# A change to a kernel

A Trainium2 kernel in raw Bass. Each change is traced through the code before it is run; then its result is given, and at the end why.

## The inputs

From the reference program:

~~~python
D_MODEL = 1024
BATCH = 1
SEQ = 512
DEPTH = 2
N_MIXERS = 2
HEAD_DIM = 64
V_DIM = 2 * HEAD_DIM
N_HEADS = D_MODEL // V_DIM
QK_WIDTH = N_HEADS * 2 * HEAD_DIM
V_WIDTH = N_HEADS * V_DIM
ROT_DIM = HEAD_DIM // 4
ROPE_THETA = 500000.0
Q_BLOCK = 128
CONV_WIDTH = 3
CONV_DIM = D_MODEL
D_FF = 4 * D_MODEL
EPS = 1e-6
N_ATTN = (DEPTH + 1) // 2
N_CONV = DEPTH // 2
N_A_LAYERS = DEPTH // 2
N_B_LAYERS = DEPTH - N_A_LAYERS
DN_ALPHA = (2 * DEPTH) ** 0.25
DN_BETA = (8 * DEPTH) ** -0.25
SSD_EXPAND = 2
SSD_D_INNER = SSD_EXPAND * D_MODEL
SSD_HEAD_DIM = 64
SSD_N_HEADS = SSD_D_INNER // SSD_HEAD_DIM
SSD_N_GROUPS = 8
SSD_HEADS_PER_GROUP = SSD_N_HEADS // SSD_N_GROUPS
SSD_D_STATE = 128
SSD_CONV = 4
SSD_CHUNK = 128
SSD_GN = SSD_N_GROUPS * SSD_D_STATE
SSD_CONV_DIM = SSD_D_INNER + 2 * SSD_GN
SSD_IN_DIM = 2 * SSD_D_INNER + 2 * SSD_GN + SSD_N_HEADS
SSD_DT_MIN = 0.001
SSD_DT_MAX = 0.1
MLA_N_HEADS = D_MODEL // 128
MLA_Q_RANK = 384
MLA_KV_RANK = 256
MLA_NOPE = 128
def setup_inputs(seed=0):
    out = dict(first_inputs(seed))
    for name, value in second_inputs(seed + 1).items():
        if name != "x":
            out[name + "_2"] = value
    return out
def setup_inputs(seed=0):
    import zlib
    import numpy as np
    out = dict(_drawn_inputs(seed))
    spreads = {}
    factors = {'attn_lambda_q2': 8.0,
     'norm_mlp_post': 3.092,
     'ssd_conv_b_2': 8.0,
     'ssd_D_2': 8.0,
     'ssd_norm_g_2': 8.0,
     'kv_norm_g_2': 8.0,
     'kv_up_k_2': 3.083,
     'q_down_proj_2': 2.676,
     'q_norm_g_2': 8.0,
     'q_up_proj_2': 2.731,
     'ffn_conv_b_2': 6.678}
    for name, (base, spread) in spreads.items():
        noise = np.random.default_rng([zlib.crc32(name.encode()), seed]).standard_normal(out[name].shape)
        drawn = base * np.exp(spread * noise) if base else spread * noise
        out[name] = __import__('jax').numpy.asarray(drawn.astype(out[name].dtype))
    for name, factor in factors.items():
        out[name] = (out[name] * factor).astype(out[name].dtype)
    return out
~~~

## The kernel

This version passes the check below. Parts that the changes do not touch are left out, as marked.

~~~python
import math
from contextlib import ExitStack, contextmanager
import numpy as np
import concourse.bass as bass
from concourse import mybir
F32 = mybir.dt.float32
F32R = mybir.dt.float32r
I32 = mybir.dt.int32
ACT = mybir.ActivationFunctionType
ALU = mybir.AluOpType
AX_X = mybir.AxisListType.X
P = 128
T = 512
TB = T // P
D = 1024
DT_ = D // P
HEADS = 8
NEG = -float(2 ** 100)
SEED = 8
# ... lines 20 to 26 left out
EPS = 1e-6
# ... lines 28 to 32 left out
SSD_H = 32
HPG = 4
PD = 64
# ... lines 36 to 44 left out
TRI_W = (512, 512, 256)
# ... lines 46 to 61 left out
class Stage:
    def __init__(self, name, iters, slabs, ring):
        self.name, self.iters, self.slabs, self.ring = name, iters, slabs, ring
        self.first = None
# ... lines 66 to 68 left out
    def end(self):
        return self.first + len(self.slabs) * self.iters
class Slab:
    def __init__(self, slot, k, width, source, use, freed):
        self.slot, self.k, self.width, self.source, self.use, self.freed = slot, k, width, source, use, freed
def loop(eng, n, start=0):
    return range(start, n)
SECTIONS = ("attention", "mlp 0", "conv", "mlp 1", "ssd", "ffn 0", "mla", "ffn 1")
def program(nc, a, out, sections=SECTIONS):
    ctx = ExitStack()
    V, NV = vector_columns()
    C, NC = constant_columns()
# ... lines 81 to 88 left out
    hh = sb("hh", [P, DT_, T], F32R)
    hl = sb("hl", [P, DT_, T], F32R)
# ... lines 91 to 97 left out
    tmp = sb("tmp", [P, 6, T])
# ... lines 99 to 102 left out
    ps = ctx.enter_context(nc.psum_tensor("ps", [P, 8, T], F32))
    ident, ones = con[:, C["ident"]:C["ident"] + P], con[:, C["ones"]:C["ones"] + P]
# ... lines 105 to 112 left out
    gather = cb[:, 2, :]
    r_two, r_four, r_sum = fac[:, 0:4], fac[:, 4:8], fac[:, 8:12]
    lam2 = sm[:, 61:63]
    def new(name):
        return ctx.enter_context(nc.semaphore(name))
    class s:
        landed = [new(f"landed{k}") for k in range(RING)]
        hi_done = new("hi_done")
# ... lines 121 to 126 stand in the diff
        bank_free = new("bank_free")
        const_in = new("const_in")
        x_in = new("x_in")
        const_r = new("const_r")
        stat_in = new("stat_in")
        stat_used = new("stat_used")
# ... lines 133 to 141 left out
        acc_done = new("acc_done")
        out_done = new("out_done")
        squared = new("squared")
        hid_hi = new("hid_hi")
        hid_lo = new("hid_lo")
        conv_read = new("conv_read")
# ... lines 148 to 188 left out
        ot_lo = new("ot_lo")
# ... lines 190 to 200 left out
        decay_done = new("decay_done")
# ... lines 202 to 204 left out
        w_lo = new("w_lo")
# ... lines 206 to 216 left out
        sc_conv = new("sc_conv")
# ... lines 218 to 230 left out
        z_silu = new("z_silu")
# ... lines 232 to 236 left out
        m_out_lo = new("m_out_lo")
# ... lines 238 to 341 left out
    for st in stream:
        st.first = len(slabs)
# ... lines 344 to 360 left out
    class Split:
        def __init__(self):
            self.hi_next = self.lo_next = 0
        def hi(self, act, end):
            while self.hi_next < min(end, len(slabs)):
# ... lines 366 to 370 left out
        def lo(self, pool, end):
            while self.lo_next < min(end, len(slabs)):
# ... lines 373 to 385 left out
    def lo_stage(pool, st):
        split.lo(pool, st.end + lead(st))
    def wait_product(eng, st, pos, i):
        eng.wait_ge(s.multiplied, st.at(pos, i) + 1)
# ... lines 390 to 393 left out
    def multiply(pe, st, pos, i, po, xh, xl, x0, col0=0, m=P, first=True, last=True, signal=True, ready=None):
        slab = slabs[st.at(pos, i)]
        slot, k, width = slab.slot, slab.k, slab.width
        pe.wait_ge(s.lo_done, st.at(pos, i) + 1)
        for j in range(k):
            if ready:
                ready(j)
            c = j * width + col0
            end = product(pe, po, wh[:, slot, c:c + m], wl[:, slot, c:c + m], xh[:, x0 + j, :], xl[:, x0 + j, :],
# ... lines 403 to 409 stand in the diff
            h.ready(pe, j)
            for pos, po in parts:
                slot, width = slabs[st.at(pos, i)].slot, slabs[st.at(pos, i)].width
                w = slice(j * width, j * width + po.shape[0])
# ... lines 414 to 421 stand in the diff
        tallies[name] = tallies.get(name, 0) + n
        return tallies[name] - n
    class Dense:
        def __init__(self, st, xh, xl, parts, ready, kind, gather=None, from_parts=False):
            self.gather, self.from_parts = gather, from_parts
            self.st, self.xh, self.xl, self.parts, self.ready, self.kind = st, xh, xl, parts, ready, kind
            self.tiles = len(st.slabs) // parts
            self.ring = min(self.tiles, 4)
            self.bank = 4 if parts > 1 or self.tiles > 4 else 0
            self.before = acc_before[0]
            acc_before[0] += self.tiles * st.iters
            self.g0 = tally("gathered", DT_ + 1) if gather else 0
            self.sq0 = tally("acc_sq", DT_) if gather == "squares" else 0
        def tensor(self, pe):
            st = self.st
            for i in loop(pe, st.iters):
                for t in range(self.tiles):
                    pe.wait_ge(s.acc_done, self.tiles * i + (SEED + self.before + t - self.ring + 1))
                    x0 = 0
                    for q in range(self.parts):
                        pos = t * self.parts + q
                        multiply(pe, st, pos, i, ps[:, self.bank + t % self.ring, :], self.xh, self.xl, x0, first=q == 0,
                                 last=q == self.parts - 1,
                                 ready=(lambda j, x0=x0: self.ready(pe, x0 + j)) if t == 0 else None)
                        x0 += st.slabs[pos][0]
        def scalar(self, act):
            st = self.st
            for i in loop(act, st.iters):
                for t in range(self.tiles):
                    hi_after(act, st, (t + 1) * self.parts - 1, i)
                    if self.gather == "squares":
                        j = self.tiles * i + t
                        act.wait_ge(s.acc_done, j + (SEED + self.before + 1))
                        act.wait_ge(s.gathered, j + (SEED + self.g0))
                        act.activation(tmp[:, 4 + t % 2, :], tile(acc, j), ACT.Square).then_inc(s.acc_sq, 1)
        def vector(self, dve):
            st = self.st
            if self.gather:
                dve.memset(gather, 0.0).then_inc(s.gathered, 1)
            for i in loop(dve, st.iters):
                for t in range(self.tiles):
                    wait_product(dve, st, (t + 1) * self.parts - 1, i)
                    j = self.tiles * i + t
                    m, po = tile(acc, j), ps[:, self.bank + t % self.ring, :]
                    if self.kind == "copy":
                        dve.tensor_copy(m, po).then_inc(s.acc_done, 1)
                    elif self.kind == "add":
                        dve.tensor_tensor(m, m, po, ALU.add).then_inc(s.acc_done, 1)
                    elif self.from_parts:
                        dve.scalar_tensor_tensor(m, tile(hh, j).bitcast(F32), DN_ALPHA, po, ALU.mult,
                                                 ALU.add).then_inc(s.half_sum, 1)
                        dve.wait_ge(s.half_sum, j + 1)
                        dve.scalar_tensor_tensor(m, tile(hl, j).bitcast(F32), DN_ALPHA, m, ALU.mult,
                                                 ALU.add).then_inc(s.acc_done, 1)
                    else:
                        dve.scalar_tensor_tensor(m, tile(xT, j), DN_ALPHA, po, ALU.mult,
                                                 ALU.add).then_inc(s.acc_done, 1)
                    if self.gather:
                        if self.gather == "squares":
                            dve.wait_ge(s.acc_sq, j + (self.sq0 + 1))
                            src = tmp[:, 4 + t % 2, :]
                        else:
                            dve.wait_ge(s.acc_done, j + (SEED + self.before + 1))
                            src = m
                        dve.wait_ge(s.gathered, j + (SEED + self.g0 + 1))
# ... lines 487 to 493 stand in the diff
    tiles_before = [0]
    hidden_before = [0]
    class Up:
        def __init__(self, st, h, norm):
            self.norm = norm
            self.st, self.h, self.tiles = st, h, 4
            self.before = tiles_before[0]
            tiles_before[0] += self.tiles * st.iters
            self.hid = hidden_before[0]
            hidden_before[0] += self.tiles * st.iters
            self.sq = squares_before[0]
            squares_before[0] += self.tiles * st.iters
# ... lines 506 to 517 stand in the diff
                    wait_product(act, self.st, t, i)
                    act.wait_ge(s.squared, 4 * i + (SEED + self.sq + t - 1))
                    act.activation(tmp[:, t % 2, :], ps[:, t, :], ACT.Relu).then_inc(s.bank_free, 1)
                    hi_after(act, self.st, t, i)
# ... lines 522 to 530 stand in the diff
                                      ALU.mult).then_inc(s.squared, 1)
                    dve.wait_ge(s.hid_hi, 4 * i + (self.hid + t + 1))
                    dve.tensor_tensor(tile(bl, 4 * i + t), tmp[:, 2 + t % 2, :],
                                      tile(bh, 4 * i + t).bitcast(F32), ALU.subtract).then_inc(s.hid_lo, 1)
        def gpsimd(self, pool):
            lo_stage(pool, self.st)
# ... lines 537 to 539 left out
    class Reduction:
        count = 0
        stats = 0
        pows = 0
        def __init__(self, n, width, eps, bank, squares=True, gathered=None, factor=False):
            self.gathered, self.factor = gathered, factor
            self.n, self.scale, self.eps, self.bank, self.squares = n, 1.0 / width, eps, bank, squares
            self.r, self.s0, self.p = Reduction.count, Reduction.stats, Reduction.pows
            self.q0 = Reduction.sq
            Reduction.count += 1
            Reduction.stats += n
            Reduction.pows += squares
            Reduction.sq += n * (not gathered)
        sq = 0
        def square(self, act, j, src):
            act.wait_ge(s.stat_used, SEED + self.s0 + j - 1)
# ... lines 556 to 562 stand in the diff
                src = tmp[:, 4 + j % 2, :]
            for b in range(TB):
                end = pe.matmul(ps[:, 7, b:b + 1], src[:, b * P:(b + 1) * P], ones[:, 0:1],
                                start=j == 0 and b == 0, stop=j == self.n - 1, skip_group_check=True)
            end.then_inc(s.stat_used, 1)
        def tensor(self, pe):
            for j in range(self.n):
                self.stat(pe, j)
            self.spread(pe)
        def spread(self, pe):
            pe.wait_ge(s.diag_done, self.r + 1)
            pe.matmul(ps[:, self.bank, :], ones, diag[:], start=True, stop=True).then_inc(s.bc_done, 1)
        def vector(self, dve):
            dve.wait_ge(s.stat_used, SEED + self.s0 + self.n)
# ... lines 577 to 596 left out
            dve.tensor_tensor(diag[:].rearrange("p (b t) -> p b t", b=TB),
                              ident.rearrange("p (a t) -> p a t", a=1).to_broadcast([P, TB, P]),
                              r.rearrange("p (b a) -> p b a", a=1).to_broadcast([P, TB, P]),
                              ALU.mult).then_inc(s.diag_done, 1)
        def gpsimd(self, pool):
            if self.squares:
                pool.wait_ge(s.var_done, self.r + 1)
# ... lines 604 to 625 stand in the diff
            self.link(dve)
        def square_of(self, dve):
            dve.tensor_tensor(r_four, r_two, r_two, ALU.mult).then_inc(s.factor_done, 1)
# ... lines 629 to 647 stand in the diff
            self.h = tally("h", DT_)
        def ready(self, pe, k):
            pe.wait_ge(s.h_lo, self.h + k + 1)
    class PreNorm:
        def __init__(self, gain, layer, waits):
            self.gain, self.layer, self.waits = gain, layer, waits
            self.red = Reduction(DT_, D, EPS, 4)
            self.h, self.new = tally("h", DT_), tally("h_new", DT_)
        def scalar(self, act):
            for j in range(DT_):
                self.waits(act, j)
                self.red.square(act, j, xT[:, j, :])
            for j in range(DT_):
                act.wait_ge(s.h_new, self.new + j + 1)
                act.activation(hh[:, j, :], acc[:, j, :], ACT.Copy).then_inc(s.h_hi, 1)
        def tensor(self, pe):
            self.red.tensor(pe)
        def vector(self, dve):
            self.red.vector(dve)
            self.red.ready(dve)
            def low(j):
                dve.wait_ge(s.h_hi, self.h + j + 1)
                dve.tensor_tensor(hl[:, j, :], acc[:, j, :], hh[:, j, :].bitcast(F32),
                                  ALU.subtract).then_inc(s.h_lo, 1)
            for j in range(DT_):
                self.waits(dve, j)
                dve.scalar_tensor_tensor(acc[:, j, :], xT[:, j, :], v(self.gain, self.layer * DT_ + j),
                                         ps[:, 4, :], ALU.mult, ALU.mult).then_inc(s.h_new, 1)
                if j > 0:
                    low(j - 1)
            low(DT_ - 1)
        def gpsimd(self, pool):
            self.red.gpsimd(pool)
        def ready(self, pe, k):
            pe.wait_ge(s.h_lo, self.h + k + 1)
    class PostNorm:
        def __init__(self, gain, layer, dense, then=None, factor=None):
            self.gain, self.layer, self.dense = gain, layer, dense
            self.red = Reduction(1, D, EPS, 6, gathered=dense, factor=factor)
            self.then = then()
            self.n = tally("norm", DT_)
            self.x = tally("x", DT_)
        def scalar(self, act):
            if self.then:
                for j in range(DT_):
                    self.done(act, j)
                    g = v(self.then.gain, self.then.layer * DT_ + j) if self.then.gain else 1.0
                    act.activation(hh[:, j, :], xT[:, j, :], ACT.Copy, scale=g).then_inc(s.h_hi, 1)
                    if self.then.gain:
                        self.then.square(act, j, xT[:, j, :])
            split.hi(act, split.hi_next + (2 if self.then.gain else 1))
        def tensor(self, pe):
            self.red.tensor(pe)
        def vector(self, dve):
            self.red.vector(dve)
            self.red.ready(dve)
            def add(j):
                dve.wait_ge(s.normed, self.n + j + 1)
                dve.tensor_tensor(xT[:, j, :], xT[:, j, :], acc[:, j, :], ALU.add).then_inc(s.x_new, 1)
            def low(j):
                dve.wait_ge(s.h_hi, self.then.h + j + 1)
                if self.then.gain:
                    dve.scalar_tensor_tensor(hl[:, j, :], xT[:, j, :], v(self.then.gain, self.then.layer * DT_ + j),
                                             hh[:, j, :].bitcast(F32), ALU.mult, ALU.subtract).then_inc(s.h_lo, 1)
                else:
                    dve.tensor_tensor(hl[:, j, :], xT[:, j, :], hh[:, j, :].bitcast(F32),
                                      ALU.subtract).then_inc(s.h_lo, 1)
            for j in range(DT_ + 1):
                if j < DT_:
                    dve.scalar_tensor_tensor(acc[:, j, :], acc[:, j, :], v(self.gain, self.layer * DT_ + j),
                                             ps[:, 6, :], ALU.mult, ALU.mult).then_inc(s.normed, 1)
                if j > 0 and self.then:
                    low(j - 1)
                if j < DT_:
# ... lines 722 to 727 stand in the diff
    ORDER = (3, 2, 0, 1)
    SCORED = {3: (1, 2), 2: (6, 6), 0: (6, 6), 1: (8, 8)}
    MAXED = {3: 1, 2: 3, 0: 3, 1: 4}
    SCORE = {(c, 3): (c, 0) for c in range(2)} | {(c, 2): (2 + c, 0) for c in range(2)}
    SCORE |= {(c, 0): (2 + c, 384) for c in range(2)} | {(c, 1): (4, 256 * c) for c in range(2)}
    POFF = {0: 0, 1: 128, 2: 384, 3: 768}
    def attended(eng_transpose, src, done):
        for kt in (0, 1, 3, 2):
            bank, off = TRI[kt]
            for b in range(kt, TB):
                end = eng_transpose(ps[:, bank, off + (b - kt) * P:off + (b - kt + 1) * P],
                                    src[:, POFF[b] + kt * P:POFF[b] + (kt + 1) * P], ident)
            if kt != 1:
                end.then_inc(done, 1)
    class DiffAttention:
        V_, Q_, K_, A_ = 8, 9, 10, 11
        cos, sin = cb[:, 0, :], cb[:, 1, :]
        prob = [acc[:, 2:5, :].rearrange("p a t -> p (a t)"), acc[:, 5:8, :].rearrange("p a t -> p (a t)")]
        def __init__(self, st, h):
            self.st, self.h = st, h
        def project(self, pe, h, c):
            multiply(pe, self.st, c, h, ps[:, 5 + c, :], hh, hl, 0)
        def scores(self, pe, h):
            pe.wait_ge(s.qk_lo, 2 * h + 2)
            for b in ORDER:
                for c in range(2):
                    bank, off = SCORE[c, b]
                    n, q0 = (b + 1) * P, b * P
# ... lines 756 to 760 left out
                    product(pe, ps[:, bank, off:off + n],
                            bh[rows, self.Q_, q0:q0 + P], bl[rows, self.Q_, q0:q0 + P],
# ... lines 763 to 768 left out
        def values(self, pe, h):
            pe.wait_ge(s.at_lo, 3 * h + 3)
            for b in range(TB):
                for kt in range(b + 1):
# ... lines 773 to 775 left out
                    end = product(pe, ps[:, 4, b * P:(b + 1) * P], bh[:, self.A_ + t, w], bl[:, self.A_ + t, w],
                                  bh[:, self.V_, k], bl[:, self.V_, k], kt == 0, kt == b)
            end.then_inc(s.pv_done, 1)
# ... lines 779 to 782 left out
        def turn_v(self, pe, h):
            pe.wait_ge(s.raw_done, 3 * h + 3)
            for b in range(TB):
                end = pe.transpose(ps[:, 7, b * P:(b + 1) * P], tmp[:, 2, b * P:(b + 1) * P], ident)
            end.then_inc(s.vt_done, 1)
        def out_transposed(self, pe, h, v_head):
            pe.wait_ge(s.v_lo, v_head + 1)
            pe.wait_ge(s.o_norm, h + 1)
            for b in range(TB):
                end = pe.transpose(ps[:, 7, b * P:(b + 1) * P], tmp[:, 5, b * P:(b + 1) * P], ident)
            end.then_inc(s.ot_done, 1)
        def tensor(self, pe):
# ... lines 795 to 797 left out
            def body(h, before):
# ... lines 799 to 805 left out
                if before:
                    pe.wait_ge(s.ot_lo, h + SEED)
# ... lines 808 to 819 left out
            pe.wait_ge(s.ot_lo, SEED + HEADS - 1)
# ... lines 821 to 905 left out
        def out_norm(self, dve, h):
            dve.wait_ge(s.o_sq, 4 * h + 4)
            dve.tensor_scalar(ovar, oss, 1.0 / P, EPS, ALU.mult, ALU.add).then_inc(s.o_var, 1)
# ... lines 909 to 929 left out
        def out_lo(self, dve, h):
            dve.wait_ge(s.ot_hi, h + 1)
            dve.scalar_tensor_tensor(tile(bl, h), ps[:, 7, :], subg, tile(bh, h).bitcast(F32),
                                     ALU.mult, ALU.subtract).then_inc(s.ot_lo, 1)
# ... lines 934 to 965 left out
        def ready(self, pe, k):
            pe.wait_ge(s.ot_lo, SEED + k + 1)
    class ShortConv:
        r, r_squared = cb[:, 0, :], cb[:, 1, :]
        def __init__(self, st, h):
            self.st, self.h = st, h
            self.hid = hidden_before[0]
            hidden_before[0] += DT_
        def tensor(self, pe):
            def tiles(i, u):
# ... lines 976 to 986 stand in the diff
        def scalar(self, act):
            for i in loop(act, 4):
                for u in range(2):
                    if i == 0 and u == 0:
                        self.h.red.ready(act)
                        act.activation(self.r, ps[:, 6, :], ACT.Copy).then_inc(s.conv_factor, 1)
                        act.activation(self.r_squared, ps[:, 6, :], ACT.Square).then_inc(s.conv_factor, 1)
# ... lines 994 to 1000 left out
        def vector(self, dve):
            self.h.red.vector(dve)
# ... lines 1003 to 1026 left out
        def gpsimd(self, pool):
            self.h.red.gpsimd(pool)
            lo_stage(pool, self.st)
    class LayerNorm:
        def __init__(self, gain, bias, layer, dense, last=False):
            self.gain, self.bias, self.layer, self.last = gain, bias, layer, last
            self.mean = Reduction(1, D, 0.0, 5, squares=False, gathered=dense)
            self.var = Reduction(DT_, D, LN_EPS, 6)
            self.cen, self.n, self.x = tally("centered", DT_), tally("norm", DT_), tally("ln_x", DT_)
            self.h = 0 if last else tally("h", DT_)
# ... lines 1037 to 1039 left out
        def scalar(self, act):
# ... lines 1041 to 1043 left out
            for j in range(DT_):
                act.wait_ge(s.normed, self.n + j + 1)
                b = v(self.bias, self.layer * DT_ + j)
                if not self.last:
                    act.activation(hh[:, j, :], acc[:, j, :], ACT.Identity, bias=b).then_inc(s.h_hi, 1)
                act.activation(xT[:, j, :], acc[:, j, :], ACT.Identity, bias=b).then_inc(s.ln_x, 1)
            split.hi(act, split.hi_next + RING - LEAD)
        def vector(self, dve):
            self.mean.vector(dve)
            self.mean.ready(dve)
            for j in range(DT_):
                dve.tensor_tensor(acc[:, j, :], acc[:, j, :], ps[:, 5, :], ALU.subtract).then_inc(s.centered, 1)
            self.var.vector(dve)
            self.var.ready(dve)
            def low(j):
                dve.wait_ge(s.h_hi, self.h + j + 1)
                dve.scalar_tensor_tensor(hl[:, j, :], acc[:, j, :], v(self.bias, self.layer * DT_ + j),
                                         hh[:, j, :].bitcast(F32), ALU.add, ALU.subtract).then_inc(s.h_lo, 1)
            for j in range(DT_):
                dve.scalar_tensor_tensor(acc[:, j, :], acc[:, j, :], v(self.gain, self.layer * DT_ + j),
                                         ps[:, 6, :], ALU.mult, ALU.mult).then_inc(s.normed, 1)
                if j > 0 and not self.last:
                    low(j - 1)
            if not self.last:
                low(DT_ - 1)
# ... lines 1069 to 1072 left out
        def done(self, eng, j):
            eng.wait_ge(s.ln_x, self.x + j + 1)
        def ready(self, pe, k):
            pe.wait_ge(s.h_lo, self.h + k + 1)
    class GatedUp:
        def __init__(self, st, layer, tile0, h):
            self.fresh = tile0 == 0
            self.st, self.w0, self.b0, self.h = st, layer * 3 * 2 * FFN_T + tile0, layer * 2 * FFN_T + tile0, h
            self.before = tally("ffn_bank", 4 * st.iters)
            self.n = tally("ffn_tiles", 2 * st.iters)
            self.hid = hidden_before[0]
            hidden_before[0] += 2 * st.iters
        def taps(self, n, tap, i, u):
            return v("ffn_w", 2 * i + (self.w0 + tap * 2 * FFN_T + n * FFN_T + u))
        def tensor(self, pe):
            if self.fresh:
                pe.wait_ge(s.conv_read, SEED + self.before)
                multiply_together(pe, self.st, [(t, ps[:, t, :]) for t in range(4)], 0, self.h)
            for i in loop(pe, self.st.iters, int(self.fresh)):
                for t in range(4):
                    pe.wait_ge(s.conv_read, 4 * i + (SEED + self.before + t - 3))
                    multiply(pe, self.st, t, i, ps[:, t, :], hh, hl, 0)
        def scalar(self, act):
            for i in loop(act, self.st.iters):
                for u in range(2):
# ... lines 1098 to 1104 left out
                    act.wait_ge(s.conv_read, 4 * i + (SEED + self.before + 2 * u + 1))
# ... lines 1106 to 1108 left out
        def vector(self, dve):
            for i in loop(dve, self.st.iters):
                for u in range(2):
                    for n in range(2):
                        x, y = ps[:, 2 * u + n, :], tmp[:, 3 * u + n, :]
                        dve.wait_ge(s.ffn_scaled, 4 * i + (2 * self.n + 2 * u + n + 1))
                        dve.scalar_tensor_tensor(y[:, 1:T], x[:, 0:T - 1], self.taps(n, 1, i, u), y[:, 1:T],
                                                 ALU.mult, ALU.add).then_inc(s.ffn_tap, 1)
                        dve.wait_ge(s.ffn_tap, 4 * i + (2 * self.n + 2 * u + n + 1))
                        dve.scalar_tensor_tensor(y[:, 2:T], x[:, 0:T - 2], self.taps(n, 0, i, u), y[:, 2:T],
                                                 ALU.mult, ALU.add).then_inc(s.conv_read, 1)
                    gate, value, th = (tmp[:, 3 * u + n, :] for n in range(3))
                    dve.wait_ge(s.ffn_gate, 2 * i + (self.n + u + 1))
                    dve.scalar_tensor_tensor(gate, th, 1.0, gate, ALU.add, ALU.mult).then_inc(s.ffn_silu, 1)
                    dve.wait_ge(s.ffn_silu, 2 * i + (self.n + u + 1))
                    dve.scalar_tensor_tensor(value, gate, 0.5, value, ALU.mult, ALU.mult).then_inc(s.ffn_hidden, 1)
                    dve.wait_ge(s.hid_hi, 2 * i + (self.hid + u + 1))
                    dve.tensor_tensor(tile(bl, 2 * i + u), value, tile(bh, 2 * i + u).bitcast(F32),
                                      ALU.subtract).then_inc(s.hid_lo, 1)
        def gpsimd(self, pool):
            lo_stage(pool, self.st)
    class Latents:
# ... lines 1131 to 1133 left out
        def __init__(self, st, h):
            self.st, self.h = st, h
            self.kv = Reduction(2, KV_RANK, EPS, 6)
            self.q = Reduction(3, Q_RANK, EPS, 6)
# ... lines 1138 to 1146 left out
        def scalar(self, act):
# ... lines 1148 to 1159 left out
            for n, (t, put) in enumerate(zip(self.TILES, self.PUT)):
                act.wait_ge(s.kvq_norm, n + 1)
                act.activation(hh[:, put, :], acc[:, t, :], ACT.Copy).then_inc(s.kvq_hi, 1)
            act.wait_ge(s.kr_done, 3)
            act.activation(hh[0:64, 5, :], acc[0:64, 2, :], ACT.Copy).then_inc(s.kvq_hi, 1)
# ... lines 1165 to 1215 left out
    class LatentAttention:
        QN, QR, KN, V_, A_ = 8, 9, 10, 11, 12
# ... lines 1218 to 1221 left out
        def __init__(self, st):
            self.st = st
# ... lines 1224 to 1226 left out
        def project_kv(self, pe, h):
# ... lines 1228 to 1231 left out
            for b in range(TB):
                tok = slice(b * P, (b + 1) * P)
                for j in range(k):
                    w = slice(j * width, (j + 1) * width)
                    end = product(pe, ps[:, 7, tok], hh[:, j, tok], hl[:, j, tok], wh[:, slot, w], wl[:, slot, w],
                                  j == 0, j == k - 1)
            end.then_inc(s.multiplied, 1)
# ... lines 1239 to 1252 left out
        def values(self, pe, h):
            pe.wait_ge(s.m_v_lo, h + 1)
            pe.wait_ge(s.m_out_lo, h + SEED)
            for kt in range(TB):
                t, off = TRI[kt]
                w, k = slice(off, off + (TB - kt) * P), slice(kt * P, (kt + 1) * P)
                end = product(pe, ps[:, 3, kt * P:T], bh[:, self.V_, k], bl[:, self.V_, k],
                              bh[:, self.A_ + t, w], bl[:, self.A_ + t, w], kt == 0, kt == TB - 1)
            end.then_inc(s.m_pv, 1)
# ... lines 1262 to 1354 left out
        def low(self, dve, h, n, t, src, rows=P):
            dve.wait_ge(s.m_hi, 3 * h + n + 1)
            dve.tensor_tensor(bl[0:rows, t, :], src, bh[0:rows, t, :].bitcast(F32), ALU.subtract).then_inc(s.m_lo, 1)
# ... lines 1358 to 1373 left out
        def out_lo(self, dve, h):
            dve.wait_ge(s.m_out_hi, h + 1)
            dve.tensor_tensor(tile(bl, h), ps[:, 3, :], tile(bh, h).bitcast(F32), ALU.subtract).then_inc(s.m_out_lo, 1)
# ... lines 1377 to 1401 left out
        def ready(self, pe, k):
            pe.wait_ge(s.m_out_lo, SEED + k + 1)
# ... lines 1404 to 1407 left out
    class StepSizes:
        def __init__(self, st, h):
            self.st, self.h = st, h
        def tensor(self, pe):
            multiply(pe, self.st, 0, 0, ps[0:SSD_H, 5, :], hh, hl, 0, m=SSD_H, ready=lambda j: self.h.ready(pe, j))
        def turn(self, pe):
            pe.wait_ge(s.cum_done, 4)
            for r in range(TB):
# ... lines 1416 to 1418 left out
                end = pe.transpose(ps[:, 5, P + r * SSD_H:P + (r + 1) * SSD_H], acc[0:SSD_H, 0, r * P:(r + 1) * P],
                                   ident[0:SSD_H, 0:SSD_H])
            end.then_inc(s.cum_t, 1)
# ... lines 1422 to 1453 left out
        def tables(self, dve):
            dve.wait_ge(s.cum_done, 4)
            for p in range(3):
                src = xT[0:SSD_H, p, 0:TRI_W[p]]
                dve.tensor_copy(CUM[p][0:SSD_H], src).then_inc(s.cum_n, 1)
# ... lines 1459 to 1467 left out
    class Ssd:
        B_, C_, X_, W_ = 8, 9, 10, 12
# ... lines 1470 to 1474 left out
        def __init__(self, st, half, steps, before):
            self.before = before
            self.st, self.g0, self.i0, self.steps = st, GROUPS // 2 * half, half, steps
        def project(self, pe, i, pos):
            j = i + self.g0
            if pos in (1, 2):
                pe.wait_ge(s.z_silu, 2 * j + (SEED + pos - 2))
            else:
                pe.wait_ge(s.sc_conv, 4 * j + (SEED + max(0, pos - 2)))
            multiply(pe, self.st, pos, i - self.i0, ps[:, pos % 3, :], hh, hl, 0)
        def cb_products(self, pe, i):
# ... lines 1486 to 1488 left out
            for r in (0, 1, 3, 2):
                row, off = TRI[r]
                k = slice(r * P, (r + 1) * P)
                end = product(pe, ps[:, 3 + row, off:off + T - r * P], bh[:, self.B_, k], bl[:, self.B_, k],
                              bh[:, self.C_, r * P:T], bl[:, self.C_, r * P:T], True, True)
                if r != 1:
                    end.then_inc(s.cb_done, 1)
        def decays(self, pe, i, k):
# ... lines 1497 to 1502 left out
            for r in (0, 1, 3, 2):
# ... lines 1504 to 1506 left out
                end = pe.matmul(ps[:, 3 + row, off:off + P], mask_r, ident_r, start=False, stop=True)
                if r != 1:
                    end.then_inc(s.decay_done, 1)
        def outputs(self, pe, i, k):
            j = i + self.g0
            pe.wait_ge(s.w_lo, 12 * j + (3 * k + 3 + SEED))
            pe.wait_ge(s.y_copied, 4 * j + (k + SEED))
            for r in range(TB):
# ... lines 1515 to 1518 left out
                end = product(pe, ps[0:PD, 6, r * P:T], bh[:, self.X_ + r // 2, x], bl[:, self.X_ + r // 2, x],
                              bh[:, self.W_ + row, w], bl[:, self.W_ + row, w], r == 0, r == TB - 1)
            end.then_inc(s.y_done, 1)
        def group_sums(self, pe, i, p):
            pe.wait_ge(s.y_sq, 2 * (i + self.g0) + p + 1)
            for b in range(TB):
                end = pe.matmul(ps[:, 7, b:b + 1], tmp[:, 5, b * P:(b + 1) * P], ones[:, 0:1],
                                start=p == 0 and b == 0, stop=p == 1, skip_group_check=True)
            end.then_inc(s.y_stat, 1)
        def group_spread(self, pe, i):
            pe.wait_ge(s.y_diag, i + self.g0 + 1)
            pe.matmul(ps[:, 7, :], ones, diag[:], start=True, stop=True).then_inc(s.y_bc, 1)
        def turn_x(self, pe, i):
            j = i + self.g0
            for c in range(TB):
                for p in range(2):
# ... lines 1535 to 1537 left out
                    end = pe.transpose(ps[:, 3 + c // 2, o:o + P], x[:, c * P:(c + 1) * P], ident)
                if c % 2:
                    end.then_inc(s.x_nat, 1)
# ... lines 1541 to 1588 left out
        def gate(self, act, i, n):
            j = i + self.g0
            act.wait_ge(s.sc_conv, 4 * j + (SEED + n + 1))
# ... lines 1592 to 1608 left out
        def head_exps(self, act, i, k):
            j = i + self.g0
            act.wait_ge(s.w_lo, 12 * j + (3 * k + SEED))
            for n, r in enumerate((0, 1, 3, 2)):
                row, off = TRI[r]
                act.wait_ge(s.decay_done, 12 * j + (SEED + 3 * k + (1, 2, 2, 3)[n]))
# ... lines 1615 to 1630 left out
        def y_square(self, act, i, p):
# ... lines 1632 to 1634 left out
            act.activation(tmp[:, 5, :], self.y[p], ACT.Square).then_inc(s.y_sq, 1)
# ... lines 1636 to 1683 left out
        def select(self, dve, i):
            j = i + self.g0
            dve.wait_ge(s.decay_done, 12 * j + SEED)
# ... lines 1687 to 1689 left out
        def weights(self, dve, i, k):
# ... lines 1691 to 1701 left out
            for p in range(3):
                dve.wait_ge(s.w_hi, 12 * j + 3 * k + p + 1)
                w = slice(0, TRI_W[p])
                dve.tensor_tensor(bl[:, self.W_ + p, w], self.decay[:, p, w], bh[:, self.W_ + p, w].bitcast(F32),
                                  ALU.subtract).then_inc(s.w_lo, 1)
        def taps(self, dve, i, n):
# ... lines 1708 to 1710 left out
            for d in (1, 2, 3):
                op = dve.scalar_tensor_tensor(y[:, d:T], x[:, 0:T - d], self.conv_col(i, n, 3 - d), y[:, d:T],
                                              ALU.mult, ALU.add)
                op.then_inc(s.sc_conv if d == 3 else s.sc_tap, 1)
# ... lines 1715 to 1725 left out
        def z_silus(self, dve, i, n):
            dve.wait_ge(s.z_gate, 2 * (i + self.g0) + n + 1)
            dve.scalar_tensor_tensor(self.zs[n], tmp[:, 2 + 2 * n, :], 1.0, ps[:, 1 + n, :],
                                     ALU.add, ALU.mult).then_inc(s.z_silu, 1)
# ... lines 1730 to 1839 left out
        def vector(self, dve):
            dve.memset(half4, -0.5).then_inc(s.lam_in, 1)
            dve.wait_ge(s.const_in, 10 * 16)
            dve.tensor_copy(ident_r, ident).then_inc(s.const_r, 1)
            dve.tensor_copy(cr[:, P:], acc[:, 0:2, :].rearrange("p a t -> p (a t)")[:, 0:P + HPG * P])\
                .then_inc(s.const_r, 1)
            for n in range(2):
                dve.tensor_tensor(tmp[:, 2 * n, 0:64], tmp[:, 2 * n, 0:64], tmp[:, 2 * n + 1, 0:64],
                                  ALU.mult).then_inc(s.lam_sum, 1)
                dve.wait_ge(s.lam_sum, 2 * n + 1)
                dve.reduce_sum(lam2[:, n:n + 1], tmp[:, 2 * n, 0:64], axis=AX_X).then_inc(s.lam_sum, 1)
            dve.tensor_scalar(vec[:, V["ssd_w"]:V["ssd_b"] + 32], vec[:, V["ssd_w"]:V["ssd_b"] + 32], 0.5, None,
                              ALU.mult).then_inc(s.lam_done, 1)
            dve.tensor_scalar(subg, v("subln"), 1.0 - LAMBDA_INIT, None, ALU.mult).then_inc(s.lam_done, 1)
            dve.wait_ge(s.lam_exp, 1)
            dve.scalar_tensor_tensor(lam, lam2[:, 1:2], -LAMBDA_INIT, lam2[:, 0:1],
                                     ALU.add, ALU.subtract).then_inc(s.lam_done, 1)
            dve.wait_ge(s.lam_done, 3)
# ... lines 1858 to 1867 left out
    def x_loaded(eng, j):
        eng.wait_ge(s.x_in, 32)
    class Finish:
        def __init__(self, waits):
            self.waits = waits
# ... lines 1873 to 1882 left out
    for n, section in enumerate(sections):
# ... lines 1884 to 1897 left out
        elif section == "conv":
# ... lines 1899 to 1902 left out
            x, h = post.done, post.then
        elif section.startswith("mlp"):
            layer = int(section[-1])
            norm = h
            for half in range(2):
                up, down = st_mlp[layer, half]
                hid = hidden_before[0]
                add(Up(up, h, norm=half == 0))
                kind = ("copy",) if half == 0 else ("add", "squares")
                d = add(Dense(down, bh, bl, 2, hidden_ready(hid), *kind))
            post = add(PostNorm("mlp_post", layer, d, next_input, factor=norm))
            x, h = post.done, post.then
# ... lines 1915 to 1938 left out
    steps.append(Finish(x))
    with nc.Block() as block:
        @block.sync
        def _(sp):
            steps[0].sync(sp)
            load_slabs(sp)
# ... lines 1945 to 1951 stand in the diff
                step.gpsimd(pool)
        @block.scalar
        def _(act):
            for step in steps[:-1]:
                step.scalar(act)
        @block.vector
# ... lines 1958 to 1969 left out
def packed_vectors(x):
    at, n = vector_columns()
    rows = np.zeros((n, P), np.float32)
    def put(name, arr):
        arr = np.ascontiguousarray(arr).reshape(-1)
        k = -(-arr.size // P)
        rows[at[name]:at[name] + k].reshape(-1)[:arr.size] = arr
    put("mix_pre", x["norm_mixer_pre"])
    put("mix_post", x["norm_mixer_post"])
    put("mlp_pre", x["norm_mlp_pre"])
    put("mlp_post", x["norm_mlp_post"])
    put("conv_w", x["conv_w"])
    put("subln", x["attn_subln_g"])
    put("ssd_w", x["ssd_conv_w_2"])
    put("ssd_b", x["ssd_conv_b_2"])
    put("ssd_norm", x["ssd_norm_g_2"])
    put("ssd_D", np.repeat(x["ssd_D_2"], PD))
    put("A_log", np.tile(x["ssd_A_log_2"].reshape(-1), 2))
    put("dt_bias", np.tile(x["ssd_dt_bias_2"].reshape(-1), 2))
    put("kv_g", x["kv_norm_g_2"])
    put("q_g", x["q_norm_g_2"])
    put("ffn_w", x["ffn_conv_w_2"])
    put("ffn_b", x["ffn_conv_b_2"])
    put("ln_mix_g", x["ln_mix_g_2"])
    put("ln_mix_b", x["ln_mix_b_2"])
    put("ln_ffn_g", x["ln_ffn_g_2"])
    put("ln_ffn_b", x["ln_ffn_b_2"])
# ... lines 1997 to 2052 left out
~~~

## The check

Each version is built for the chip and then run in the instruction-level simulator with its race detector on. The run must end, and the outputs must be finite and agree with the reference within bounds. A version can fail by a data race, a semaphore race, a deadlock, NaN or inf, wrong values, a read of memory that it has not written, or a refusal by the build. The simulator fills memory that was never written with NaN and refuses most reads of bytes that still belong to an earlier tile.

## Change 1, to the kernel above

~~~diff
--- before.py
+++ after.py
@@ -121,6 +121,8 @@
         lo_done = new("lo_done")
         multiplied = new("multiplied")
         gathered = new("gathered")
+        sq_put = new("sq_put")
+        sq_added = new("sq_added")
         acc_sq = new("acc_sq")
         half_sum = new("half_sum")
         factor_done = new("factor_done")
@@ -403,7 +405,7 @@
                           first and j == 0, last and j == k - 1)
         if signal:
             end.then_inc(s.multiplied, 1)
-    def multiply_together(pe, st, parts, i, h, after=None):
+    def multiply_together(pe, st, parts, i, h):
         for pos, _ in parts:
             pe.wait_ge(s.lo_done, st.at(pos, i) + 1)
         for j in range(DT_):
@@ -414,8 +416,6 @@
                 end = product(pe, po, wh[:, slot, w], wl[:, slot, w], hh[:, j, :], hl[:, j, :], j == 0, j == DT_ - 1)
                 if j == DT_ - 1:
                     end.then_inc(s.multiplied, 1)
-            if after:
-                after(pe, j)
     acc_before = [0]
     tallies = {}
     def tally(name, n):
@@ -487,7 +487,7 @@
                         dve.tensor_tensor(gather, gather, src, ALU.add).then_inc(s.gathered, 1)
         def gpsimd(self, pool):
             lo_stage(pool, self.st)
-        def all_gathered(self, eng):
+        def all_added(self, eng):
             eng.wait_ge(s.gathered, SEED + self.g0 + DT_ + 1)
         def done(self, eng, j):
             eng.wait_ge(s.acc_done, SEED + self.before + j + 1)
@@ -506,12 +506,13 @@
         def tensor(self, pe):
             if self.norm:
                 pe.wait_ge(s.bank_free, SEED + self.before)
-                multiply_together(pe, self.st, [(t, ps[:, t, :]) for t in range(4)], 0, self.h,
-                                  after=self.h.after)
+                multiply_together(pe, self.st, [(t, ps[:, t, :]) for t in range(4)], 0, self.h)
             for i in loop(pe, self.st.iters, int(self.norm)):
                 for t in range(4):
                     pe.wait_ge(s.bank_free, 4 * i + (SEED + self.before + t - 3))
                     multiply(pe, self.st, t, i, ps[:, t, :], hh, hl, 0)
+                    if self.norm and i == 1 and t == 0:
+                        self.h.stat(pe)
         def scalar(self, act):
             for i in loop(act, self.st.iters):
                 for t in range(4):
@@ -522,9 +523,9 @@
                     act.wait_ge(s.squared, 4 * i + (SEED + self.sq + t + 1))
                     act.activation(tile(bh, 4 * i + t), tmp[:, 2 + t % 2, :], ACT.Copy).then_inc(s.hid_hi, 1)
         def vector(self, dve):
-            if self.norm:
-                self.h.vector(dve)
             for i in loop(dve, self.st.iters):
+                if self.norm and i == 2:
+                    self.h.vector(dve)
                 for t in range(4):
                     dve.wait_ge(s.bank_free, 4 * i + (SEED + self.before + t + 1))
                     dve.tensor_tensor(tmp[:, 2 + t % 2, :], tmp[:, t % 2, :], tmp[:, t % 2, :],
@@ -556,7 +557,7 @@
             act.activation(tmp[:, 4 + j % 2, :], src, ACT.Square).then_inc(s.stat_in, 1)
         def stat(self, pe, j):
             if self.gathered:
-                self.gathered.all_gathered(pe)
+                self.gathered.all_added(pe)
                 src = gather
             else:
                 pe.wait_ge(s.stat_in, self.q0 + j + 1)
@@ -604,22 +605,44 @@
                 pool.tensor_tensor(rstd4, stat4, half4, ALU.pow).then_inc(s.rstd_done, 1)
         def ready(self, eng):
             eng.wait_ge(s.bc_done, self.r + 1)
+    class Summed:
+        def __init__(self):
+            self.p0 = tally("sq_put", DT_)
+            self.a0 = tally("sq_added", DT_ - 1)
+        def square(self, act, j, src):
+            if j > 2:
+                act.wait_ge(s.sq_added, SEED + self.a0 + j - 2)
+            act.activation(self.put(j), src, ACT.Square).then_inc(s.sq_put, 1)
+        def put(self, j):
+            return gather if j == 0 else tmp[:, 4 + j % 2, :]
+        def add_up(self, pool):
+            for j in range(1, DT_):
+                pool.wait_ge(s.sq_put, self.p0 + j + 1)
+                if j > 1:
+                    pool.wait_ge(s.sq_added, SEED + self.a0 + j - 1)
+                pool.tensor_tensor(gather, gather, self.put(j), ALU.add).then_inc(s.sq_added, 1)
+        def all_added(self, eng):
+            eng.wait_ge(s.sq_added, SEED + self.a0 + DT_ - 1)
     class Deferred:
         def __init__(self, gain, layer):
             self.gain, self.layer = gain, layer
-            self.s0, self.q0 = Reduction.stats, Reduction.sq
-            Reduction.stats += DT_
-            Reduction.sq += DT_
+            self.s0 = Reduction.stats
+            Reduction.stats += 1
             self.h, self.f = tally("h", DT_), tally("factor", 5)
-            self.n = DT_
-            self.gathered = None
             self.links = 0
-        square, stat = Reduction.square, Reduction.stat
+            self.summed = Summed()
+            self.square = self.summed.square
+        def stat(self, pe):
+            self.summed.all_added(pe)
+            for b in range(TB):
+                end = pe.matmul(ps[:, 7, b:b + 1], gather[:, b * P:(b + 1) * P], ones[:, 0:1],
+                                start=b == 0, stop=True, skip_group_check=True)
+            end.then_inc(s.stat_used, 1)
         def link(self, dve):
             self.links += 1
             dve.wait_ge(s.factor_done, self.f + self.links)
         def vector(self, dve):
-            dve.wait_ge(s.stat_used, SEED + self.s0 + DT_)
+            dve.wait_ge(s.stat_used, SEED + self.s0 + 1)
             dve.tensor_scalar(r_two, ps[:, 7, 0:4], 1.0 / D, EPS, ALU.mult, ALU.add).then_inc(s.factor_done, 1)
             self.link(dve)
             dve.reciprocal(r_two, r_two).then_inc(s.factor_done, 1)
@@ -629,19 +652,15 @@
             self.link(dve)
         def ready(self, pe, k):
             pe.wait_ge(s.h_lo, self.h + k + 1)
-        def after(self, pe, j):
-            self.stat(pe, j)
     class DeferredSpread:
         def __init__(self, gain, layer):
             self.gain, self.layer = gain, layer
-            self.red = Reduction(DT_, D, EPS, 6)
+            self.summed = Summed()
+            self.red = Reduction(1, D, EPS, 6, gathered=self.summed)
+            self.square = self.summed.square
             self.h = tally("h", DT_)
-        def square(self, act, j, src):
-            self.red.square(act, j, src)
         def ready(self, pe, k):
             pe.wait_ge(s.h_lo, self.h + k + 1)
-        def after(self, pe, j):
-            self.red.stat(pe, j)
     class Plain:
         gain = None
         def __init__(self):
@@ -722,6 +741,8 @@
                     add(j)
         def gpsimd(self, pool):
             self.red.gpsimd(pool)
+            if self.then.gain:
+                self.then.summed.add_up(pool)
             split.lo(pool, split.lo_next + (2 if self.then.gain else 1))
         def done(self, eng, j):
             eng.wait_ge(s.x_new, self.x + j + 1)
@@ -976,11 +997,12 @@
                 for n, read in enumerate((s.c_copied, s.conv_u, s.gated)):
                     pe.wait_ge(read, 2 * i + (SEED + u - 1))
                     multiply(pe, self.st, 3 * u + n, i, ps[:, 3 * u + n, :], hh, hl, 0)
-            multiply_together(pe, self.st, [(n, ps[:, n, :]) for n in range(3)], 0, self.h, after=self.h.after)
+            multiply_together(pe, self.st, [(n, ps[:, n, :]) for n in range(3)], 0, self.h)
             multiply(pe, self.st, 3, 0, ps[:, 3, :], hh, hl, 0)
+            self.h.red.stat(pe, 0)
+            multiply(pe, self.st, 4, 0, ps[:, 4, :], hh, hl, 0)
             self.h.red.spread(pe)
-            for n in (1, 2):
-                multiply(pe, self.st, 3 + n, 0, ps[:, 3 + n, :], hh, hl, 0)
+            multiply(pe, self.st, 5, 0, ps[:, 5, :], hh, hl, 0)
             for i in loop(pe, 4, 1):
                 tiles(i, 0)
                 tiles(i, 1)
@@ -1945,7 +1967,7 @@
             steps[-1].sync(sp)
         @block.gpsimd
         def _(pool):
-            for sem in (s.gathered, s.bank_free, s.conv_read, s.acc_done, s.stat_used, s.squared, s.ot_lo, s.m_out_lo, s.sc_conv, s.z_silu, s.w_lo, s.decay_done,
+            for sem in (s.gathered, s.sq_added, s.bank_free, s.conv_read, s.acc_done, s.stat_used, s.squared, s.ot_lo, s.m_out_lo, s.sc_conv, s.z_silu, s.w_lo, s.decay_done,
                         s.y_copied, s.y_lo, s.y_stat, s.c_copied, s.conv_u, s.gated):
                 pool.sem_inc(sem, SEED)
             for step in steps[:-1]:
~~~

### Trace

1. The diff, in order.
 - Two semaphores are added, `sq_put` and `sq_added`.
 - `multiply_together` loses `after`.
 - `Dense.all_gathered` is renamed `all_added`.
 - `Up.tensor` runs `self.h.stat(pe)` after the product of i=1, t=0 (bank 7). `Up.vector` runs `self.h.vector` at the start of i=2.
 - `Reduction.stat` calls `all_added`.
 - `Summed` is new: ACT squares into `gather` (j=0) or `tmp[:, 4 + j % 2, :]`, and Pool adds them into `gather`.
 - `Deferred` and `DeferredSpread` use it, with one stat each instead of eight.
 - `PostNorm.gpsimd` runs `add_up` before `split.lo`.
 - `ShortConv.tensor` now runs slabs 0..2, slab 3, stat, slab 4, spread, slab 5.
 - `sq_added` joins the SEED list.

2. Do the `Summed` counts protect the two tmp slots? Add j brings `sq_added` to SEED + a0 + j.
 - Square j=1 writes tmp 5 and j=2 writes tmp 4; neither has an earlier square in its slot, since j=0 went to `gather`.
 - Square j=3 rewrites tmp 5 and waits SEED + a0 + 1, so add 1 is done.
 - Square j=7 waits a0 + 5, and add 5 was the last reader of tmp 5.
 - The slots are protected.

3. Does Pool read finished data? Add 1 waits `sq_put` p0+2, so puts 0 and 1 are complete, as ScalarE's queue is strict FIFO. Add 2 waits p0+3 and `sq_added` a0+1. Add 7 waits p0+8 and a0+6. The Trainium skill warns that consecutive Pool instructions are no barrier between cores, and here each add waits for its predecessor. Both operands are fp32 in SBUF, which is legal for Pool. The tallies advance by 8 and 7, matching the increments.

4. Can ACT's first put overwrite `gather` while PostNorm's own stat reads it? The put follows `self.done(act, j)`, that is `x_new`. DVE raises that after `normed`, which follows `bc_done`, `diag_done` and `stat_used`, the signal of the PE read. DVE's additions into `gather` precede that PE read through `all_added`. The Dense squares in tmp 4 and 5 were consumed by the same additions. That closes it.

5. Who writes `gather` next? The next is `dve.memset(gather, 0.0)` in a squares Dense. For MLP, the half-0 Up has already made DVE wait `stat_used` SEED + s0 + 1, and that PE read itself follows `all_added`. For conv, `self.h.red.vector(dve)` waits the same kind of count. `Up` uses tmp 0..3 only, so the Pool reads of tmp 4 and 5 meet no write there.

6. Stat counting: PostNorm creates its `Reduction(1, ...)` first and then calls `then()`, so the deferred stat takes the following number. PE executes them in that order. `Deferred` adds 1 to `Reduction.stats` and nothing to `Reduction.sq`, matching that it no longer raises `stat_in`. `DeferredSpread` passes a truthy `gathered`, so its `sq` growth is 0 too. The factor chain still follows the same links, and its reader comes in the later PostNorm.

7. PSUM bank 7: matmul b=0 has start and clears the bank's bits; b=1..3 overwrite separate columns with clear bits. The result is four correct sums. Dense half 0 later uses banks 4 and 5, not bank 7. Could a later write overwrite bank 7 before DVE reads it? Dense half 0's first tile needs the hidden tiles through `hid_lo`. A half of MLP has 32/2 = 16 tiles, hence 4 iterations, and DVE's `h.vector` at i=2 precedes the last eight `hid_lo` increments. With `multiply` calling `ready` for all 16 parts at t=0, bank 7 is safe.

8. Deadlock in Up? PE's stat at i=1 waits only `sq_added`. Pool's adds wait only ACT puts, and ACT's puts wait `x_new` and older adds. DVE `low(j-1)` waits `h_hi`, which ACT raises before square j-1. DVE waits for stat only at i=2, while PE reaches stat after i=1, t=0. That product needs bank 0 freed by ACT, whose wait on `squared` is fed by DVE in i=0. No cycle appears. The iteration i=2 exists, so `r_two` is made.

9. `add_up` before `split.lo`: the adds finish without any new slab, since the squares read xT. ACT's closing `split.hi` follows its squares. No cycle. `self.then.gain` is already read unguarded by the split lines, and `Plain` has gain None, so `summed` is read only on classes that own it.

10. ShortConv's order: slab 4 is now multiplied before `self.h.red.spread(pe)`. ACT at i=0, u=0 first executes `self.h.red.ready(act)`, waiting `bc_done` from that spread. So slab 4's high part must already be made by the preceding stage's lead plus `split.hi_next + 2`. Pool may still make its low part after `var_done`, since stat comes before slab 4; only the high part is at stake. The earlier order needed four slabs (0..3) before spread, and this one needs five. If the preceding lead is 3 or more, 3 + 2 = 5 suffices; at 2, PE waits `lo_done` for slab 4 while ACT waits `bc_done`, a deadlock. `LEAD`, `RING`, `lead` and `hi_after` are left out. Up's four-slab `multiply_together` likewise proves only four. This remains open.

11. The rest of ShortConv: stat writes bank 7, slab 4 bank 4, spread bank 6 and slab 5 bank 5. The old readers of banks 4..7 are behind `h_lo`. DVE's `red.vector` waits the single `stat_used`, its count matching n=1. Pool's `red.gpsimd` waits `var_done`, which needs only stat. The slab positions 3, 4, 5 remain in order.

12. Semaphore seeding: Pool adds SEED to `sq_added` before its own additions, and every wait on it includes SEED. All its increments come from Pool, and all `sq_put` increments come from ACT, so no count can be met by another party's increment. No SBUF tensor is added.

13. Weighing: the data paths, counts and banks close. The riskiest new access is ACT's overwrite of `gather` at j=0, closed by the `x_new` wait. The one open danger is the one-slab-deeper need before spread, which would be a deadlock if the lead is only 2. No printed line establishes that shortage, so the forecast is a pass, with deadlock as the main alternative.

Verdict before the run: it passes the check (chance of passing: 66 in 100).

### Result

The version passed the check. It also gave the right result on a Trainium2 chip.

## Why change 1 passed

A near version failed with a data race:

~~~text
RaceCondition: Single-core race (core 0)
WRITE(tmp) without proper synchronization with prior op READ(tmp) which is Pool instruction #57, but this WRITE is only synchronized with Pool instructions through #55.
Prior Instruction I-1100 :  PL TensorTensor wait:S[sq_added]>=13 out=[dt.float32@cb_set+1024:[[1536, 128], [1, 512]]] in=[dt.float32@cb_set+1024:[[1536, 128], [1, 512]], dt.float32@tmp_set+1536:[[3072, 128], [1, 512]]] op=AluOpType.add  update:S[sq_added]++1
[cut]
~~~

From that version to this one:

~~~diff
--- before.py
+++ after.py
@@ -611,9 +611,9 @@
             self.a0 = tally("sq_added", DT_ - 1)
         def square(self, act, j, src):
-            if j > 3:
-                act.wait_ge(s.sq_added, SEED + self.a0 + j - 3)
+            if j > 2:
+                act.wait_ge(s.sq_added, SEED + self.a0 + j - 2)
             act.activation(self.put(j), src, ACT.Square).then_inc(s.sq_put, 1)
         def put(self, j):
-            return gather if j == 0 else tmp[:, 3 + j % 3, :]
+            return gather if j == 0 else tmp[:, 4 + j % 2, :]
         def add_up(self, pool):
             for j in range(1, DT_):
~~~

The easiest place to break is the lag of Pool behind ACT. `add_up` may still be reading the last squares after ACT has finished them and MLP 0's `Up` has begun. The line that keeps this right is `return gather if j == 0 else tmp[:, 4 + j % 2, :]`: `Up` writes only `tmp[:, t % 2, :]` and `tmp[:, 2 + t % 2, :]`, slots 0 to 3.

The near version used `tmp[:, 3 + j % 3, :]`. Its message shows Pool reading `tmp_set+1536`, which is 3 × 512, slot 3, under `S[sq_added]>=13`. With SEED 8 and a0 = 0, 8 + j - 1 = 13 gives j = 6, and 3 + 6 % 3 = 3. ACT's last square, j = 7, waited there for SEED + a0 + 4, so add 4. If #57 is add 6, #55 is add 4, exactly the limit the message names. The writer is not printed; likely it is DVE's `tmp[:, 2 + t % 2, :]` at t = 1.

Here ACT's square 7 waits for add 5, so adds 6 and 7 can still lag, but they read slots 4 and 5. For the MLP, later squares there follow `self.h.vector(dve)` at i = 2, whose `stat_used` wait stands behind `all_added`. The rule, that a reuse needs a wait covering the earlier read, comes from the message and the code.

The trace in hindsight. Step 5 decided it: "`Up` uses tmp 0..3 only" closes the risk the near version met. Step 13 instead ranked the `gather` overwrite as riskiest.

Step 8 is false twice. "whose wait on `squared` is fed by DVE in i=0": the product at i=1, t=0 waits `bank_free` SEED + before + 1, raised by ACT at i=0, t=0, whose `squared` wait is SEED + sq - 1, met without any square of i=0. "Pool's adds wait only ACT puts": from j = 2 they also wait `sq_added` SEED + a0 + j - 1. Neither creates a cycle.

Step 10 rested on the left-out `LEAD`, `lead` and `hi_after`; the pass settles that slab 4 before spread does not deadlock. ShortConv's use of tmp is largely left out, and step 5 did not examine it.

To carry over. When summing of squares moves to an engine that the next stage's first writers do not wait for, list every tmp slot that stage writes and check that the slots still being read are disjoint from them, or that a wait covers the last reads. Slot-reuse waits inside the new class do not cover the last reads against the next stage's writers.
